# A change to a kernel

A Trainium2 kernel in raw Bass. Each change is traced through the code before it is run; then its result is given, and at the end why.

## The inputs

From the reference program:

~~~python
D_MODEL = 2048
BATCH = 1
SEQ = 512
DEPTH = 1
N_MIXERS = 4
N_SWA = (DEPTH + 3) // N_MIXERS
N_RWKV = (DEPTH + 2) // N_MIXERS
N_MLSTM = (DEPTH + 1) // N_MIXERS
N_FOX = DEPTH // N_MIXERS
SWA_HEAD_DIM = 64
SWA_HEADS = D_MODEL // SWA_HEAD_DIM
SWA_KV_HEADS = SWA_HEADS // 8
SWA_GROUP = SWA_HEADS // SWA_KV_HEADS
SWA_WIDTH = SWA_HEADS * SWA_HEAD_DIM
SWA_KV_WIDTH = SWA_KV_HEADS * SWA_HEAD_DIM
SWA_IN = 2 * SWA_WIDTH + 2 * SWA_KV_WIDTH
SWA_WINDOW = 128
SWA_BLOCK = 128
REL_BUCKETS = 32
REL_MAX_DIST = 128
RWKV_HEAD_DIM = 64
RWKV_HEADS = D_MODEL // RWKV_HEAD_DIM
RWKV_DECAY_LORA = 96
RWKV_AAA_LORA = 96
RWKV_N_MIX = 6
MLSTM_HEADS = 8
MLSTM_V_DIM = D_MODEL // MLSTM_HEADS
MLSTM_QK_DIM = MLSTM_V_DIM // 2
MLSTM_QK_WIDTH = MLSTM_HEADS * MLSTM_QK_DIM
MLSTM_V_WIDTH = MLSTM_HEADS * MLSTM_V_DIM
MLSTM_IN = 2 * MLSTM_QK_WIDTH + 3 * MLSTM_V_WIDTH + 2 * MLSTM_HEADS
MLSTM_CHUNK = 128
FOX_HEAD_DIM = 64
FOX_HEADS = D_MODEL // FOX_HEAD_DIM
FOX_BLOCK = 128
def setup_inputs(seed=0):
    out = dict(first_inputs(seed))
    for name, value in second_inputs(seed + 1).items():
        if name != "x":
            out[name + "_2"] = value
    return out
def setup_inputs(seed=0):
    import zlib
    import numpy as np
    out = dict(_drawn_inputs(seed))
    spreads = {}
    factors = {'swa_norm': 4.499,
     'swa_q_gain': 8.0,
     'swa_k_gain': 8.0,
     'swa_sinks': 8.0,
     'norm_w_2': 3.905,
     'q_norm_w_2': 8.0,
     'k_norm_w_2': 7.46,
     'lambda_q1_2': 4.056,
     'lambda_k1_2': 2.952,
     'subln_w_2': 8.0}
    for name, (base, spread) in spreads.items():
        noise = np.random.default_rng([zlib.crc32(name.encode()), seed]).standard_normal(out[name].shape)
        drawn = base * np.exp(spread * noise) if base else spread * noise
        out[name] = __import__('jax').numpy.asarray(drawn.astype(out[name].dtype))
    for name, factor in factors.items():
        out[name] = (out[name] * factor).astype(out[name].dtype)
    return out
~~~

## The kernel

This version passes the check below. Parts that the changes do not touch are left out, as marked.

~~~python
import math
from contextlib import ExitStack
import numpy as np
import concourse.bass as bass
from concourse import mybir
P = 128
TOK = 512
META = 16
ALL = META + TOK
D = 2048
KC = D // P
NB = TOK // P
QTR = KC // 4
POINTS = 8
HEADS, KV, HD = 32, 4, 64
# ... lines 16 to 18 left out
UNITS = 4
BUCKETS, MAX_DIST = 32, 128
REL_COLS = 3 * P - 1
# ... lines 22 to 46 left out
    before = (k < m).astype(f)
# ... lines 48 to 69 left out
def build(nc, x, rel_bias, norm1, w_in1, q_gain1, k_gain1, sinks, w_out1, meta, norm2, w_in2, q_gain2, k_gain2,
          lq1, lk1, lq2, lk2, subln, w_out2, c_mats, c_rope, c_causal, c_strict, c_rel, rel_rows, x1, out):
    with ExitStack() as ctx:
        def sb(name, shape, dt=F32, scope=ctx):
            return scope.enter_context(nc.sbuf_tensor(name, shape, dt))
        def sem(name):
            return ctx.enter_context(nc.semaphore(name))
# ... lines 77 to 81 left out
        mixed = sb("mixed", [P, KC, TOK])
        rows = mixed[:, :, :].rearrange("p (t a) n -> p t (a n)", t=NB)
        mats = sb("mats", [P, 4, P])
        ident, head_ones, ones, before = (mats[:, i, :] for i in range(4))
# ... lines 86 to 90 left out
        eps = sb("eps", [P, 2])
        chain_raw = sb("chain_raw", [P, ALL])
        shared = ExitStack()
        qd = sb("qd", [P, 2, TOK], F32R, scope=shared)
        shared.close()
        chain_sq = sb("chain_sq", [P, ALL])
        chain_rs = sb("chain_rs", [P, ALL])
        gate_e = sb("gate_e", [P, TOK])
        shared = ExitStack()
        gate_raw = sb("gate_raw", [P, TOK], scope=shared)
        y_col = sb("y_col", [P, TOK], scope=shared)
        shared.close()
        shared = ExitStack()
        kd_h = sb("kd_h", [P, 2, TOK], F32R, scope=shared)
        shared.close()
        lk_l = sb("lk_l", [P, TOK], F32R)
        later_h = sb("later_h", [P, TOK], F32R)
        one = ExitStack()
        rel = ExitStack()
        relw = sb("relw", [BUCKETS, HEADS], scope=rel)
# ... lines 111 to 130 stand in the diff
        two = ctx
        rope = sb("rope", [P, 2, ALL], scope=two)
        causal = sb("causal", [P, ALL], scope=two)
        rs2 = sb("rs2", [P, ALL], scope=two)
# ... lines 135 to 150 left out
        shared = ExitStack()
        pT2 = sb("pT2", [P, TOK], scope=shared)
        strict = pT2[:, 0:3 * P].rearrange("p (n m) -> p n m", n=3)
        shared.close()
        lk_h = sb("lk_h", [P, TOK], F32R, scope=two)
        shared = ExitStack()
        kd_l = sb("kd_l", [P, 2, TOK], F32R, scope=shared)
        shared.close()
# ... lines 159 to 169 left out
        G = ps("G", [P, 4, TOK])
        S = ps("S", [P, 2, TOK])
        T = ps("T", [P, TOK])
        O = ps("O", [P, TOK])
        raw_in = [sem(f"raw_in{i}") for i in range(2)]
        raw_late = [sem(f"raw_late{i}") for i in range(2)]
        sbq_in = sem("sbq_in")
        mats_in, c_in, c2_in, m_in, x_in = sem("mats_in"), sem("c_in"), sem("c2_in"), sem("m_in"), [sem(f"x_in{t}") for t in range(NB)]
        sets_ok = sem("sets_ok")
        w_hi, w_lo, tile_done = sem("w_hi"), sem("w_lo"), sem("tile_done")
        sq_act, sq_dve, rs_done, diag_ok, rs1_mm, rs1_ok = (
            sem(n) for n in ("sq_act", "sq_dve", "rs_done", "diag_ok", "rs1_mm", "rs1_ok"))
        gain_in, gain_t, gain_ok = sem("gain_in"), sem("gain_t"), sem("gain_ok")
        t_done, x_hi, x_lo = sem("t_done"), sem("x_hi"), sem("x_lo")
        meta_rows, meta_t, meta_f, meta_hi, meta_lo = (
# ... lines 185 to 199 stand in the diff
        sq_col, sq_sum, chunk_free, n2_stat, n2_rs = (
            sem(n) for n in ("sq_col", "sq_sum", "chunk_free", "n2_stat", "n2_rs"))
        m_sq, m_ssq, m_rs = (sem(n) for n in ("m_sq", "m_ssq", "m_rs"))
        e_raw = sem("e_raw")
        y_in, y_raw, y_t, y_sum, y_out = ([sem("y_in0"), sem("y_in1")], sem("y_raw"), sem("y_t"), sem("y_sum"),
                                          [sem("y_out0"), sem("y_out1")])
        lam_mid, lam_ok = sem("lam_mid"), sem("lam_ok")
        used = {n: sem("used_" + n) for n, *_ in TILES2}
        n_evict = sem("n_evict")
        n_raw, n_stat, n_ln, n_rs, n_kn, n_rot, n_mid = (
            sem(n) for n in ("n_raw", "n_stat", "n_ln", "n_rs", "n_kn", "n_rot", "n_mid"))
        v_raw, v_t = sem("v_raw"), sem("v_t")
        e_gate = sem("e_gate")
        d_sm, d_smn, d_min, d_s, d_neg, d_exp, d_mid, d_w, d_t, d_pT, d_pv, d_tm, d_ptm, d_pvm = (
            sem("d_" + n) for n in ("sm", "smn", "min", "s", "neg", "exp", "mid", "w", "t", "pT", "pv", "tm",
                                    "ptm", "pvm"))
        d_sq, d_stat, d_ln, d_rs, d_norm, d_out = (sem("d_" + n) for n in ("sq", "stat", "ln", "rs", "norm", "out"))
        b_z, b_abs, b_e, b_ln, b_sp, b_lk, b_c, b_a, b_pv, b_zero, b_sum, b_kh, b_kl, b_lh, b_ll, b_out = (
            sem("b_" + n) for n in ("z", "abs", "e", "ln", "sp", "lk", "c", "a", "pv", "zero", "sum", "kh", "kl", "lh", "ll",
                                    "out"))
        exact_ok = sem("exact_ok")
        df_hi, df_lo = sem("df_hi"), sem("df_lo")
        def after(eng, s, value):
            if not isinstance(value, int) or value > 0:
                eng.wait_ge(s, value)
# ... lines 225 to 231 left out
        ds = bass.ds
# ... lines 233 to 248 left out
        SWA_T = {7: 0, 9: 1, 11: 2, 13: 3}
# ... lines 250 to 259 left out
        def _(sp):
            def weights(tile, slot, w_v, col):
                for part, s in enumerate((raw_in[slot], raw_late[slot])):
                    c = slice(part * KC // 2, part * KC // 2 + KC // 2)
                    after(sp, w_lo, 4 * (tile - 2) + 2 * part + 2)
                    sp.dma_start(raw[:, slot, c, :], w_v[:, c, ds(col, P)]).then_inc(s, 16)
# ... lines 266 to 339 left out
        def _(pool):
# ... lines 341 to 368 left out
            def sinks_of(i, g):
                u = 4 * i + g
                after(pool, a_es, 8 * (u - 1))
                pool.tensor_copy(sink_u[:, g % 2, :, :], sink[:, :, ds(8 * g + 2 * i, 2)]).then_inc(sinku_ok, 1)
# ... lines 373 to 380 left out
            pool.wait_ge(a_out, 8 * UNITS)
            pool.dma_start(metar[:, :], meta).then_inc(m_in, 16)
            pool.dma_start(strict, c_strict.rearrange("k p m -> p k m")).then_inc(m_in, 16)
            for n, v in enumerate((lq1, lk1, lq2, lk2)):
                pool.dma_start(lamv[:, n, :], v.rearrange("(a n) -> a n", a=1).broadcast_to([P, HD])).then_inc(m_in, 16)
            pool.dma_start(rope[:, :, :], c_rope.rearrange("k p m -> p k m")).then_inc(c2_in, 16)
            pool.dma_start(causal[:, :], c_causal).then_inc(c2_in, 16)
            def sb_query_weights(h):
                after(pool, w_lo, 4 * (T_HEAD + 8 * h + SBQ - 2) + 4)
                pool.dma_start(raw[:, 0, :, :], w2_v[:, :, ds(P * h, P)]).then_inc(sbq_in, 16)
# ... lines 391 to 394 left out
        def _(pe):
# ... lines 396 to 415 left out
            def x_bank(c):
                return S[:, c % 2, :] if c % 4 < 2 else G[:, c % 4, :]
# ... lines 418 to 431 left out
            pe.transpose(T[:, 0:2 * KC], gain_rows, ident[0:2 * KC, 0:2 * KC]).then_inc(gain_t, 1)
            for c in range(4):
                x_transpose_in(c)
            def first_factors():
                pe.wait_ge(diag_ok, NB)
                for t in range(NB):
                    mm = pe.matmul(O[:, P * t:P * t + P], ones, diag[:, t, :], start=True, stop=True)
                mm.then_inc(rs1_mm, 1)
                pe.wait_ge(c_in, 16 * 12)
# ... lines 441 to 447 stand in the diff
                if g == KV // 2:
                    pe.wait_ge(rel_ok, 1)
                else:
                    pe.wait_ge(kv_v, 2)
                for t in range(NB):
                    mm = pe.transpose(T[:, P * t:P * t + P], chain_raw[:, P * t:P * t + P], ident)
                mm.then_inc(kv_t, 1)
            for g in range(KV):
                def at_point(p, g=g):
                    if g == 1 and p == 3:
                        first_factors()
                    if 0 < g <= KV // 2 and p == 5:
                        key_stat(g - 1)
                    if g > KV // 2 and p == 5:
                        value_transpose(g - 1)
                if g == 1:
                    pe.wait_ge(x_lo, KC)
# ... lines 465 to 471 stand in the diff
                mm.then_inc(q_stat, 1)
            def swa_scores(u, g, j):
                a, width = (0, P) if j == 0 else (P * (j - 1), 2 * P)
                if j == 0:
                    after(pe, q_lo, 2 * u + 2)
                    pe.wait_ge(kv_lo, 2 * KV)
                after(pe, a_ev, 4 * u + j - 1)
                for hh in range(2):
                    q_block = qs[:, hh, P * j:P * j + P]
                    dst = S[:, j % 2, 2 * P * hh:2 * P * hh + width]
                    pe.matmul(dst, q_block, kh2[:, g, a:a + width], start=True, stop=False)
                    mm = pe.matmul(dst, q_block, kl2[:, g, a:a + width], start=False, stop=True)
# ... lines 484 to 490 stand in the diff
                        b = 2 * s + hh
# ... lines 492 to 498 stand in the diff
                elif j == 2:
                    after(pe, a_out, 2 * u)
# ... lines 501 to 509 stand in the diff
                    swa_stat(u)
                if m in SWA_T:
                    swa_transpose(u, SWA_T[m])
                if m in SWA_S:
# ... lines 514 to 516 left out
            def swa_window(i, g, attend):
                u, gp = 4 * i + g, window(i, g)[1]
                def query_step(p):
                    if attend:
                        swa_step(u - 1, gp, 8 + p)
# ... lines 522 to 533 stand in the diff
                swa_window(0, g, attend=g > 0)
            for i in range(1, UNITS):
                for g in range(KV):
                    swa_window(i, g, attend=True)
            for m in range(8, 16):
                swa_step(4 * UNITS - 1, 3, m)
            def x_transpose(c, half):
                after(pe, r_in[half], 8 * (c - half) + 16)
                after(pe, r_col, c)
                src = chain_sq if half else chain_raw
                for t in range(NB):
                    mm = pe.transpose(T[:, P * t:P * t + P], src[:, P * t:P * t + P], ident)
                mm.then_inc(r_t, 1)
            def meta_transpose():
                pe.wait_ge(meta_rows, 1)
                pe.wait_ge(a_out, 8 * UNITS)
                for c in range(KC):
                    mm = pe.transpose(O[:, META * c:META * c + META], metar[:, P * c:P * c + P], ident[0:META, 0:META])
                mm.then_inc(meta_t, 1)
            def out1_tile(i, half, last=False):
                c = 2 * i + half
                first = isinstance(c, int) and c == 0
                if first:
# ... lines 557 to 563 stand in the diff
                        x_transpose(c, half)
                    if p == 6 and isinstance(c, int) and c == 2:
                        meta_transpose()
                gemm(T_OUT1 + c, half, [G[:, half, :]], PLAIN, at_point,
                     (lambda k: pe.wait_ge(split_lo, k + 1)) if first else None, chunk_free if last else None)
# ... lines 569 to 576 left out
            def out_transpose(c, half):
                src = chain_rs if half else y_col
                after(pe, y_raw, c + 1)
                after(pe, y_sum, c)
                for t in range(NB):
                    mm = pe.transpose(T[:, P * t:P * t + P], src[:, P * t:P * t + P], ident)
# ... lines 583 to 612 left out
            def value_rows(two, count, first, rest):
# ... lines 614 to 616 left out
                pe.transpose(G[0:META, two[1], 0:P], chain_raw[:, rest:rest + META], ident).then_inc(v_t, 1)
# ... lines 618 to 677 left out
            def sb_step(h, m):
# ... lines 679 to 690 left out
                if m in SB_C:
# ... lines 692 to 695 left out
                    masked, of = sb_mask(n)
# ... lines 697 to 753 left out
        def _(act):
# ... lines 755 to 771 left out
            def split(pair, slot, quarter, loaded):
# ... lines 773 to 778 left out
                A(wh[:, slot, q, :], raw[:, slot, q, :], ACT.Copy).then_inc(w_hi, 1)
# ... lines 780 to 782 left out
            def x_bank(c):
                return S[:, c % 2, :] if c % 4 < 2 else G[:, c % 4, :]
            def x_hi_of(c):
                act.wait_ge(t_done, c + 1)
                A(xh[:, c, META:ALL], x_bank(c), ACT.Copy, scale=gnorm[:, 0, c:c + 1]).then_inc(x_hi, 1)
# ... lines 788 to 806 left out
            A(rstd[:, 0, 0:NB], ssq[:, 0, 0:NB], ACT.Ln, bias=eps[:, 0:1], scale=1.0 / D).then_inc(rs_done, 1)
            act.wait_ge(rs_done, 1)
            A(rstd[:, 0, 0:NB], rstd[:, 0, 0:NB], ACT.Exp, scale=-0.5).then_inc(rs_done, 1)
            act.wait_ge(rs1_mm, 1)
# ... lines 811 to 827 stand in the diff
                        key_square(g - 1)
                    if m == 6 and g <= KV // 2:
# ... lines 830 to 837 stand in the diff
                if isinstance(u, int) and u == 0:
                    act.wait_ge(rs1_mm, 1)
                act.wait_ge(kv_stat, KV // 2)
                after(act, q_stat, u)
                A(chain_sq[:, 0:TOK], G[:, 0, :], ACT.Square).then_inc(q_sq, 1)
                for hh in range(2):
                    A(qs[HD * hh:HD * hh + HD, hh, :], G[HD * hh:HD * hh + HD, 0, :], ACT.Copy).then_inc(q_hi, 1)
            def q_rstd(u):
                after(act, q_var, u + 1)
                A(rq[:, 1, :], rq[:, 0, :], ACT.Ln).then_inc(q_ln, 1)
                after(act, q_ln, u + 1)
                after(act, a_ev, 4 * u)
                A(rq[:, 1, :], rq[:, 1, :], ACT.Exp, scale=-0.5).then_inc(q_rs, 1)
            def swa_evict(u, j):
                width = P if j == 0 else 2 * P
                after(act, a_s, 4 * u + j + 1)
# ... lines 854 to 856 left out
                after(act, a_t, 4 * u + j - 1)
                for hh in range(2):
                    n = 2 * j + hh
                    mm = A(p1[:, 2 * (j % 2) + hh, 0:width], S[:, j % 2, 2 * P * hh:2 * P * hh + width], ACT.Copy,
                           scale=rq[:, 1, n:n + 1])
                mm.then_inc(a_ev, 1)
            def swa_exp(u, g, j):
                width = P if j == 0 else 2 * P
                for hh in range(2):
                    n = 2 * j + hh
                    p = p1[:, 2 * (j % 2) + hh, 0:width]
                    after(act, a_neg, 8 * u + n + 1)
                    A(p, p, ACT.Exp, bias=st1[:, n, 0:1], scale=-1.0, accum_out=st1[:, n, 1:2]).then_inc(a_exp, 1)
                    after(act, sinku_ok, u + 1)
                    A(st1[:, n, 2:3], sink_u[:, g % 2, 1, hh:hh + 1], ACT.Exp, bias=st1[:, n, 0:1]).then_inc(a_es, 1)
            def swa_pT(u, j):
                width = 2 * P if j == 0 else 4 * P
# ... lines 874 to 879 stand in the diff
                A(gate_e[:, :], gate_in[:, :], ACT.Exp, scale=-1.0).then_inc(g_act, 1)
                after(act, g_act, 3 * u + 1)
                A(gate_e[:, :], gate_e[:, :], ACT.Ln, bias=1.0).then_inc(g_act, 1)
            def gate_sigmoid(u):
                after(act, g_act, 3 * u + 2)
                A(gate_e[:, :], gate_e[:, :], ACT.Exp, scale=-1.0).then_inc(g_act, 1)
            def swa_step(u, g, m):
                if m == 0:
                    q_split(u)
                if m == 2:
# ... lines 890 to 895 stand in the diff
                    swa_exp(u, g, SWA_S[m - 2])
                if m == 9:
                    gate_exp(u)
                if m == 11:
                    gate_sigmoid(u)
            def swa_window(i, g, attend):
                u = 4 * i + g
# ... lines 903 to 908 stand in the diff
                    swa_step(u, g, m)
                    if m % 2 == 0:
                        split(T_UNIT // 2 + u + 1, 0, m // 2, unit_loaded(u + 1, 0))
            for g in range(KV):
                swa_window(0, g, attend=g > 0)
            for i in range(1, UNITS):
                for g in range(KV):
                    swa_window(i, g, attend=True)
            for m in range(8, 16):
                swa_step(4 * UNITS - 1, 3, m)
            def mixed_hi():
                for c in range(KC):
                    A(xh[:, c, META:ALL], mixed[:, c, :], ACT.Copy).then_inc(split_hi, 1)
            def x_column(c, half):
                after(act, r_t, c + 1)
                after(act, x1_sum, c - 1)
                A((gate_e if half else chain_rs)[:, 0:TOK], T[:, :], ACT.Copy).then_inc(r_col, 1)
            def x1_square(c, half):
                after(act, x1_sum, c + 1)
                after(act, sq_sum, c - 1)
                A((y_col if half else gate_raw)[:, :], mixed[:, ds(c, 1), :].rearrange("p a n -> p (a n)"),
                  ACT.Square).then_inc(sq_col, 1)
            def x1_hi(c):
                act.wait_ge(chunk_free, c + 1) if c < KC - 1 else act.wait_ge(tile_done, T_OUT1 + KC)
                act.wait_ge(x1_sum, c + 1)
                A(xh[:, c, META:ALL], mixed[:, c, :], ACT.Copy, scale=gnorm[:, 1, c:c + 1]).then_inc(x_hi, 1)
# ... lines 935 to 949 left out
            def meta_rstd():
                act.wait_ge(m_ssq, 1)
                r = rstd[0:META, 1, 0:1]
                A(r, ssq[0:META, 1, 2:3], ACT.Ln, bias=eps[0:META, 0:1], scale=1.0 / D).then_inc(m_rs, 1)
                act.wait_ge(m_rs, 1)
                A(r, r, ACT.Exp, scale=-0.5).then_inc(m_rs, 1)
            def second_constants():
                act.wait_ge(lam_mid, 2)
                A(lam[:, 2:4], lam[:, 0:2], ACT.Exp).then_inc(lam_mid, 1)
                for n, m in enumerate((ident, strict[:, 0, :], strict[:, 1, :], strict[:, 2, :])):
                    A(exact[:, n, :], m, ACT.Copy).then_inc(exact_ok, 1)
            def meta_hi_part():
                act.wait_ge(meta_f, 1)
                A(xh[:, :, 0:META], later[:, 0:META * KC].rearrange("p (c m) -> p c m", c=KC), ACT.Copy).then_inc(meta_hi, 1)
            act.wait_ge(tile_done, T_OUT1)
            act.wait_ge(a_out, 8 * UNITS)
# ... lines 966 to 989 left out
            def finish(h, ti, p):
                name, _, two, _ = TILES2[ti]
                if name in ("dfq", "dfk"):
                    count = 2 * h + ti + 1
                    if p == 0:
# ... lines 995 to 997 left out
                        width = ALL if ti else TOK
                        A(chain_sq[:, 0:width], chain_raw[:, 0:width], ACT.Square).then_inc(n_raw, 1)
                    if p == 3:
# ... lines 1001 to 1005 left out
                        width = TOK if ti == 0 else ALL
                        A(chain_rs[:, 0:width], chain_rs[:, 0:width], ACT.Exp, scale=-0.5).then_inc(n_rs, 1)
                    if p == 5:
                        buf, width = (dfk, ALL) if ti else (dfq, TOK)
# ... lines 1010 to 1034 left out
            def df_split(h, p):
                if p == 3:
                    after(act, used["dfq"], h + 1)
                    after(act, used["dfk"], h + 1)
                    for c in range(2):
                        lo, hi = HD * c, HD * c + HD
                        A(qd[lo:hi, c, :], dfq[lo:hi, :], ACT.Copy).then_inc(df_hi, 1)
                if p in (4, 5):
                    after(act, b_c, 5 * h)
                    c = p - 4
                    lo, hi = HD * c, HD * c + HD
                    for to in (lo, HD - lo):
                        A(kd_h[to:to + HD, c, :], dfk[lo:hi, META:ALL], ACT.Copy).then_inc(df_hi, 1)
                if p == 6:
                    after(act, d_sm, h)
                    for c in range(2):
                        lo, hi = HD * c, HD * c + HD
                        for to in (lo, HD - lo):
                            A(kd_m[to:to + HD, c, 0, :], dfk[lo:hi, 0:META], ACT.Copy).then_inc(df_hi, 1)
            def df_step(h, m):
                if m in DF_EXP:
                    n = DF_EXP[m]
                    j = n // 2
                    width = META + P * (j + 1)
# ... lines 1059 to 1168 left out
        def _(dve):
            V = nc.vector
            def split(pair, slot, quarter):
                dve.wait_ge(w_hi, 4 * (2 * pair + slot) + quarter + 1)
                q = slice(QTR * quarter, QTR * quarter + QTR)
                V.tensor_tensor(wl[:, slot, q, :], raw[:, slot, q, :], wh[:, slot, q, :].bitcast(F32),
                                ALU.subtract).then_inc(w_lo, 1)
            V.memset(ssq[:, :, :], 1.0)
            V.memset(eps[:, 0:1], EPS)
            V.memset(eps[:, 1:2], SUBLN_EPS).then_inc(sets_ok, 1)
            def row_sum(t):
                V.tensor_tensor_reduce(kl2[:, :, :].rearrange("p a b -> p (a b)"), rows[:, t, :], rows[:, t, :], 1.0, 0.0,
                                       ALU.mult, ALU.add, ssq[:, 0, t:t + 1]).then_inc(sq_dve, 1)
            def x_bank(c):
                return S[:, c % 2, :] if c % 4 < 2 else G[:, c % 4, :]
            def x_lo_of(c):
                dve.wait_ge(x_hi, c + 1)
                V.scalar_tensor_tensor(out=xl[:, c, META:ALL], in0=x_bank(c), scalar=gnorm[:, 0, c:c + 1],
                                       in1=xh[:, c, META:ALL].bitcast(F32), op0=ALU.mult,
                                       op1=ALU.subtract).then_inc(x_lo, 1)
            dve.wait_ge(gain_t, 1)
            V.tensor_copy(gnorm[:, :, :].rearrange("p n c -> p (n c)"), T[:, 0:2 * KC]).then_inc(gain_ok, 1)
# ... lines 1191 to 1203 left out
            for t in range(NB):
                V.tensor_scalar(diag[:, t, :], ident, rstd[:, 0, t:t + 1], None, ALU.mult).then_inc(diag_ok, 1)
            V.tensor_scalar(row_eps[:, :], ssq[:, 0, 0:NB], EPS / D, EPS * EPS, ALU.mult, ALU.add)
            dve.wait_ge(c_in, 16 * 12)
            V.tensor_tensor(gains[:, 1:2], gains[:, 1:2], gains[:, 0:1], ALU.mult)
            V.tensor_scalar(gains[:, 2:3], gains[:, 2:3], HD ** -0.5, None, ALU.mult)
            V.tensor_scalar(gains[:, 4:5], gains[:, 4:5], 1.0 - LAM_INIT, None, ALU.mult)
            V.tensor_scalar(sink[:, 0, :], sink[:, 1, :], -1.0, None, ALU.mult).then_inc(sink_ok, 1)
            dve.wait_ge(rel_mm, 1)
            V.scalar_tensor_tensor(out=relb[:, :], in0=T[0:HEADS, 0:REL_COLS], scalar=HD ** 0.5, in1=relc[:, 1, :],
                                   op0=ALU.mult, op1=ALU.add).then_inc(rel_ok, 1)
            def kv_evict(g):
                dve.wait_ge(tile_done, g + 1)
                dve.wait_ge(rs1_ok, 1)
                if 0 < g <= KV // 2:
                    dve.wait_ge(kv_n, g)
                elif g:
# ... lines 1221 to 1227 stand in the diff
                                       in1=chain_rs[:, 0:TOK], op0=ALU.mult, op1=ALU.mult).then_inc(kv_n, 1)
            def key_split(c):
                for a in range(2):
                    g, lo, hi = 2 * c + a, HD * a, HD * a + HD
                    for half in range(2):
                        dve.wait_ge(kv_hi, 2 * g + 1 + half)
                        V.tensor_tensor(kl2[HD * half:HD * half + HD, g, :], qn[lo:hi, :], kh2[lo:hi, g, :].bitcast(F32),
                                        ALU.subtract).then_inc(kv_lo, 1)
# ... lines 1236 to 1243 stand in the diff
                        kv_evict(g - 1)
                    if m == 7:
                        if g <= KV // 2:
                            key_finish(g - 1)
                            key_split(g - 1)
# ... lines 1249 to 1252 left out
            def swa_bias(i, u, g, j):
                width = P if j == 0 else 2 * P
# ... lines 1255 to 1257 left out
                after(dve, a_ev, 4 * u + j + 1)
                for hh in range(2):
                    n = 2 * j + hh
                    p = p1[:, 2 * (j % 2) + hh, 0:width]
# ... lines 1262 to 1267 stand in the diff
                    n = 2 * j + hh
# ... lines 1269 to 1291 stand in the diff
                V.tensor_tensor(sg1[:, :], gate_in[:, :], gate_e[:, :], ALU.mult).then_inc(g_ok, 1)
            def gate_evict(u):
                after(dve, tile_done, T_UNIT + 2 * u + 2)
                after(dve, g_ok, u)
                V.tensor_tensor(gate_in[:, :], G[:, 1, :], rs1[:, :], ALU.mult).then_inc(g_ev, 1)
            def swa_step(i, u, g, m):
                if m == 0:
                    for hh in range(2):
                        lo, hi = HD * hh, HD * hh + HD
                        after(dve, q_hi, 2 * u + 1 + hh)
                        V.tensor_tensor(qs[HD - lo:P - lo, hh, :], G[lo:hi, 0, :], qs[lo:hi, hh, :].bitcast(F32),
                                        ALU.subtract).then_inc(q_lo, 1)
                if m == 2:
                    after(dve, q_stat, u + 1)
                    after(dve, q_ln, u)
                    of = lambda t: t.rearrange("p (j h) -> p j h", j=NB)
# ... lines 1308 to 1313 stand in the diff
                    swa_bias(i, u, g, SWA_S[m - 1])
                if m == 8:
                    gate_evict(u)
                if m == 12:
# ... lines 1318 to 1320 left out
            def swa_window(i, g, attend):
                u = 4 * i + g
                ip, gp = window(i, g)
                for m in range(8):
                    if attend:
                        swa_step(ip, u - 1, gp, 8 + m)
                    elif m == 3:
                        kv_evict(KV - 1)
                    elif m == 7:
# ... lines 1330 to 1336 left out
            for g in range(KV):
                swa_window(0, g, attend=g > 0)
            for i in range(1, UNITS):
# ... lines 1340 to 1343 left out
            def mixed_lo(base):
                for c in range(KC):
                    dve.wait_ge(split_hi, base + c + 1)
                    V.tensor_tensor(xl[:, c, META:ALL], mixed[:, c, :], xh[:, c, META:ALL].bitcast(F32),
                                    ALU.subtract).then_inc(split_lo, 1)
            def x1_add(c, half):
# ... lines 1350 to 1353 left out
                V.tensor_tensor(mixed[:, ds(c, 1), :].rearrange("p a n -> p (a n)"), G[:, half, :],
                                (gate_e if half else chain_rs)[:, 0:TOK], ALU.add).then_inc(x1_sum, 1)
            def x1_squares(c, half):
# ... lines 1357 to 1360 left out
                else:
                    dve.wait_ge(sq_sum, c)
                    V.tensor_tensor(x1_sq[:, :], x1_sq[:, :], sq, ALU.add).then_inc(sq_sum, 1)
            def x1_lo(c):
                dve.wait_ge(x_hi, KC + c + 1)
                V.scalar_tensor_tensor(out=xl[:, c, META:ALL], in0=mixed[:, c, :], scalar=gnorm[:, 1, c:c + 1],
                                       in1=xh[:, c, META:ALL].bitcast(F32), op0=ALU.mult,
                                       op1=ALU.subtract).then_inc(x_lo, 1)
# ... lines 1369 to 1375 left out
            def meta_scale():
                dve.wait_ge(m_sq, 2)
                V.tensor_tensor(ssq[0:META, 1, 2:3], ssq[0:META, 1, 0:1], ssq[0:META, 1, 1:2], ALU.add).then_inc(m_ssq, 1)
                dve.wait_ge(m_rs, 2)
                V.tensor_scalar(metar, metar, rstd[0:META, 1, 0:1], None, ALU.mult).then_inc(meta_rows, 1)
                V.memset(rs2[:, 0:META], 1.0)
            def lambda_of():
                for n in range(2):
                    V.tensor_tensor_reduce(lamv[:, 2 * n, :], lamv[:, 2 * n, :], lamv[:, 2 * n + 1, :], 1.0, 0.0,
                                           ALU.mult, ALU.add, lam[:, n:n + 1]).then_inc(lam_mid, 1)
# ... lines 1386 to 1429 left out
            def finish(h, ti, p):
                name, _, two, _ = TILES2[ti]
                if name in ("dfq", "dfk"):
                    count = 2 * h + ti + 1
                    buf = dfk if ti else dfq
                    width = ALL if ti else TOK
# ... lines 1436 to 1474 left out
            def df_split(h, p):
                if p == 4:
                    for c in range(2):
                        lo, hi = HD * c, HD * c + HD
# ... lines 1479 to 1481 left out
                if p in (5, 6):
                    c = p - 5
                    lo, hi = HD * c, HD * c + HD
# ... lines 1485 to 1488 left out
                if p == 7:
                    for c in range(2):
                        lo, hi = HD * c, HD * c + HD
# ... lines 1492 to 1495 left out
            def df_step(h, m):
# ... lines 1497 to 1504 left out
                if m in DF_S:
                    n = DF_S[m]
                    width = P * (n // 2 + 1)
# ... lines 1508 to 1515 left out
                if m in DF_W:
                    j = DF_W[m]
                    width = META + P * (j + 1)
# ... lines 1519 to 1541 left out
            def sb_step(h, m):
# ... lines 1543 to 1555 left out
                if m in SB_LK:
# ... lines 1557 to 1565 left out
                    masked, of = sb_mask(n)
# ... lines 1567 to 1650 left out
~~~

## The check

Each version is built for the chip and then run in the instruction-level simulator with its race detector on. The run must end, and the outputs must be finite and agree with the reference within bounds. A version can fail by a data race, a semaphore race, a deadlock, NaN or inf, wrong values, a read of memory that it has not written, or a refusal by the build. The simulator fills memory that was never written with NaN and refuses most reads of bytes that still belong to an earlier tile.

## Change 1, to the kernel above

~~~diff
--- before.py
+++ after.py
@@ -111,20 +111,23 @@
         relc = sb("relc", [BUCKETS, 2, REL_COLS], scope=rel)
         rel.close()
         p1 = sb("p1", [P, 4, 2 * P], scope=one)
-        relb = sb("relb", [HEADS, REL_COLS], scope=one)
         sink = sb("sink", [P, 2, HEADS], scope=one)
         sink_u = sb("sink_u", [P, 2, 2, 2], scope=one)
         bias = sb("bias", [P, 2, 2, 2 * P], scope=one)
         kh2 = sb("kh2", [P, KV, TOK], F32R, scope=one)
         kl2 = sb("kl2", [P, KV, TOK], F32R, scope=one)
-        v2 = sb("v2", [P, KV, NB, 2, HD], scope=one)
-        qn = sb("qn", [P, TOK], scope=one)
+        v2 = sb("v2", [P, KV, NB, 2, HD], F32R, scope=one)
+        shared = ExitStack()
+        qn = sb("qn", [P, TOK], scope=shared)
+        shared.close()
+        pT1_l = sb("pT1_l", [P, 2, 4 * P], F32R, scope=one)
         qs = sb("qs", [P, 2, TOK], F32R, scope=one)
         sg1 = sb("sg1", [P, TOK], scope=one)
-        pT1 = sb("pT1", [P, 2, 4 * P], scope=one)
+        pT1 = sb("pT1", [P, 2, 4 * P], F32R, scope=one)
         st1 = sb("st1", [P, 8, 8], scope=one)
         rq = sb("rq", [P, 2, 2 * NB], scope=one)
         rs1, gate_in = gate_raw, y_col
+        relb = mixed[0:HEADS, KC - 1, 0:REL_COLS]
         gain_rows = gate_e[0:2 * KC, 0:P]
         diag = sg1[:, :].rearrange("p (t n) -> p t n", t=NB)
         one.close()
@@ -185,15 +188,16 @@
             sem(n) for n in ("meta_rows", "meta_t", "meta_f", "meta_hi", "meta_lo"))
         rel_mm, rel_ok, rel_out = sem("rel_mm"), sem("rel_ok"), sem("rel_out")
         sink_ok, sinku_ok, bias_in = sem("sink_ok"), sem("sinku_ok"), [sem(f"bias_in{i}") for i in range(2)]
-        kv_raw, kv_stat, kv_ln, kv_rs, kv_n, kv_t, kv_v, kv_hi, kv_lo = (
-            sem(n) for n in ("kv_raw", "kv_stat", "kv_ln", "kv_rs", "kv_n", "kv_t", "kv_v", "kv_hi", "kv_lo"))
+        kv_act, kv_stat, kv_n, kv_t, kv_v, kv_hi, kv_lo = (
+            sem(n) for n in ("kv_act", "kv_stat", "kv_n", "kv_t", "kv_v", "kv_hi", "kv_lo"))
         kv_ev = sem("kv_ev")
         q_sq, q_stat, q_var, q_ln, q_rs, q_hi, q_lo = (
             sem(n) for n in ("q_sq", "q_stat", "q_var", "q_ln", "q_rs", "q_hi", "q_lo"))
         g_ev, g_act, g_ok = sem("g_ev"), sem("g_act"), sem("g_ok")
         a_ev = sem("a_ev")
-        a_s, a_neg, a_exp, a_es, a_mid, a_p, a_t, a_pT, a_pv, a_out = (
-            sem(n) for n in ("a_s", "a_neg", "a_exp", "a_es", "a_mid", "a_p", "a_t", "a_pT", "a_pv", "a_out"))
+        a_s, a_neg, a_exp, a_es, a_mid, a_p, a_t, a_pT, a_pl, a_pv, a_fold, a_out = (
+            sem(n) for n in ("a_s", "a_neg", "a_exp", "a_es", "a_mid", "a_p", "a_t", "a_pT", "a_pl", "a_pv", "a_fold",
+                             "a_out"))
         split_hi, split_lo = sem("split_hi"), sem("split_lo")
         r_in, r_t, r_col, x1_sum, x1_out = ([sem("r_in0"), sem("r_in1")], sem("r_t"), sem("r_col"), sem("x1_sum"),
                                             sem("x1_out"))
@@ -441,7 +445,7 @@
                 pe.wait_ge(gain_ok, 1)
                 pe.matmul(T[0:HEADS, 0:REL_COLS], relw[:, :], relc[:, 0, :], start=True, stop=True).then_inc(rel_mm, 1)
             def key_stat(c):
-                pe.wait_ge(kv_raw, c + 1)
+                pe.wait_ge(kv_act, 3 * c + 1)
                 pe.matmul(G[:, c, :], head_ones, chain_sq[:, 0:TOK], start=True, stop=True).then_inc(kv_stat, 1)
             def value_transpose(g):
                 pe.wait_ge(kv_ev, g + 1)
@@ -465,7 +469,7 @@
                 gemm(T_KV + g, g % 2, [G[:, g, :]], PLAIN, at_point, next_chunk if g == 0 else None)
             def swa_stat(u):
                 after(pe, q_sq, u + 1)
-                after(pe, a_pT, 4 * u)
+                after(pe, a_pl, 4 * u)
                 for j in range(NB):
                     mm = pe.matmul(G[:, 2, 2 * j:2 * j + 2], chain_sq[:, P * j:P * j + P], head_ones[:, 0:P:HD],
                                    start=True, stop=True)
@@ -484,7 +488,7 @@
                 mm.then_inc(a_s, 1)
             def swa_transpose(u, j):
                 after(pe, a_p, 8 * u + 2 * j + 2)
-                after(pe, a_pT, 4 * u + j - 1)
+                after(pe, a_pl, 4 * u + j - 1)
                 dst = G[:, 2, :] if j % 2 else T[:, :]
                 for s in range(1 if j == 0 else 2):
                     for hh in range(2):
@@ -492,7 +496,7 @@
                         mm = pe.transpose(dst[:, P * b:P * b + P], p1[:, 2 * (j % 2) + hh, P * s:P * s + P], ident)
                 mm.then_inc(a_t, 1)
             def swa_values(u, g, j):
-                after(pe, a_pT, 4 * u + j + 1)
+                after(pe, a_pl, 4 * u + j + 1)
                 if j == 0:
                     pe.wait_ge(kv_v, KV)
                     after(pe, a_out, 2 * u - 1)
@@ -501,9 +505,10 @@
                 dst = (G[:, 3, :] if j >= 2 else O[:, :])[:, 2 * P * (j % 2):2 * P * (j % 2) + 2 * P]
                 blocks = [0] if j == 0 else [j - 1, j]
                 for s, b in enumerate(blocks):
-                    mm = pe.matmul(dst, v2[:, g, b, :, :].rearrange("p a n -> p (a n)"),
-                                   pT1[:, j % 2, 2 * P * s:2 * P * s + 2 * P], start=(s == 0),
-                                   stop=(s == len(blocks) - 1))
+                    for part in (pT1, pT1_l):
+                        mm = pe.matmul(dst, v2[:, g, b, :, :].rearrange("p a n -> p (a n)"),
+                                       part[:, j % 2, 2 * P * s:2 * P * s + 2 * P], start=(s == 0 and part is pT1),
+                                       stop=(s == len(blocks) - 1 and part is pT1_l))
                 mm.then_inc(a_pv, 1)
             def swa_step(u, g, m):
                 if m == 2:
@@ -522,12 +527,12 @@
                     elif p == 5:
                         value_transpose(KV - 1)
                 if isinstance(u, int) and u < 2:
-                    pe.wait_ge(kv_ln, u + 1)
+                    pe.wait_ge(kv_act, 3 * u + 2)
                 after(pe, q_lo, 2 * u)
                 after(pe, q_sq, u)
                 gemm(T_UNIT + 2 * u, 0, [G[:, 0, :]], PLAIN, query_step)
                 if isinstance(u, int) and u == 0:
-                    pe.wait_ge(kv_ln, 2)
+                    pe.wait_ge(kv_act, 5)
                 after(pe, g_ev, u)
                 gemm(T_UNIT + 2 * u + 1, 1, [G[:, 1, :]], PLAIN, lambda p: swa_step(u, g, p))
             for g in range(KV):
@@ -557,7 +562,7 @@
                     pe.wait_ge(q_lo, 2 * 4 * UNITS)
                     pe.wait_ge(q_sq, 4 * UNITS)
                     pe.wait_ge(g_ev, 4 * UNITS)
-                    pe.wait_ge(a_pT, 4 * 4 * UNITS)
+                    pe.wait_ge(a_pl, 4 * 4 * UNITS)
                 after(pe, x1_sum, c - 1)
                 def at_point(p):
                     if p == 4:
@@ -811,17 +816,22 @@
             A(rs1[:, :], O[:, :], ACT.Copy).then_inc(rs1_ok, 1)
             def key_square(c):
                 act.wait_ge(kv_ev, c + 1)
-                A(chain_sq[:, 0:TOK], chain_raw[:, 0:TOK], ACT.Square).then_inc(kv_raw, 1)
+                A(chain_sq[:, 0:TOK], chain_raw[:, 0:TOK], ACT.Square).then_inc(kv_act, 1)
             def key_rstd(c):
                 act.wait_ge(kv_stat, c + 1)
-                A(chain_rs[:, 0:TOK], G[:, c, :], ACT.Ln, bias=eps[:, 0:1], scale=1.0 / HD).then_inc(kv_ln, 1)
-                act.wait_ge(kv_ln, c + 1)
-                A(chain_rs[:, 0:TOK], chain_rs[:, 0:TOK], ACT.Exp, scale=-0.5).then_inc(kv_rs, 1)
+                A(chain_rs[:, 0:TOK], G[:, c, :], ACT.Ln, bias=eps[:, 0:1], scale=1.0 / HD).then_inc(kv_act, 1)
+                act.wait_ge(kv_act, 3 * c + 2)
+                A(chain_rs[:, 0:TOK], chain_rs[:, 0:TOK], ACT.Exp, scale=-0.5).then_inc(kv_act, 1)
             def key_split(c):
                 act.wait_ge(kv_n, c + 1)
                 for a in range(2):
                     for half in (a, 1 - a):
                         A(kh2[HD * half:HD * half + HD, 2 * c + a, :], qn[HD * a:HD * a + HD, :], ACT.Copy).then_inc(kv_hi, 1)
+            def value_high(v):
+                act.wait_ge(kv_t, v + 1)
+                for a in range(2):
+                    A(v2[:, 2 * v + a, :, 0:1, :], T[:, :].rearrange("p (t a n) -> p t a n", t=NB, a=2)[:, :, a:a + 1, :],
+                      ACT.Copy).then_inc(kv_hi, 1)
             for g in range(1, KV):
                 for m in range(POINTS):
                     if m == 4 and g <= KV // 2:
@@ -830,8 +840,8 @@
                         key_rstd(g - 1)
                     if m % 2 == 0:
                         split((g + 1) // 2, (g + 1) % 2, m // 2, kv_loaded(g + 1))
-                    if m == 7 and g <= KV // 2:
-                        key_split(g - 1)
+                    if m == 7:
+                        key_split(g - 1) if g <= KV // 2 else value_high(0)
             def q_split(u):
                 after(act, tile_done, T_UNIT + 2 * u + 1)
                 after(act, a_s, 4 * u)
@@ -874,6 +884,10 @@
                 after(act, a_t, 4 * u + j + 1)
                 after(act, a_pv, 4 * u + j - 1)
                 A(pT1[:, j % 2, 0:width], (G[:, 2, :] if j % 2 else T[:, :])[:, 0:width], ACT.Copy).then_inc(a_pT, 1)
+            def swa_fold(u, half):
+                after(act, a_pv, 4 * u + 2 * half + 2)
+                after(act, a_out, 2 * u + half)
+                A(chain_rs[0:HD, 0:TOK], (G[HD:P, 3, :] if half else O[HD:P, :]), ACT.Copy).then_inc(a_fold, 1)
             def gate_exp(u):
                 after(act, g_ev, u + 1)
                 after(act, g_ok, u)
@@ -890,6 +904,8 @@
                     q_rstd(u)
                 if m in SWA_T:
                     swa_pT(u, SWA_T[m])
+                if m in (12, 15):
+                    swa_fold(u, m // 15)
                 if m in SWA_S:
                     swa_evict(u, SWA_S[m])
                 if m - 2 in SWA_S:
@@ -903,6 +919,8 @@
                 for m in range(8):
                     if attend:
                         swa_step(u - 1, window(i, g)[1], 8 + m)
+                    elif m == 7:
+                        value_high(1)
                     if m % 2 == 0:
                         split(T_UNIT // 2 + u, 1, m // 2, unit_loaded(u, 1))
                 for m in range(8):
@@ -1221,7 +1239,7 @@
                     dve.wait_ge(kv_t, g - KV // 2)
                 V.tensor_tensor(chain_raw[:, 0:TOK], G[:, g, :], rs1[:, :], ALU.mult).then_inc(kv_ev, 1)
             def key_finish(c):
-                dve.wait_ge(kv_rs, c + 1)
+                dve.wait_ge(kv_act, 3 * c + 3)
                 if c:
                     dve.wait_ge(kv_lo, 4 * c)
                 V.scalar_tensor_tensor(out=qn[:, :], in0=chain_raw[:, 0:TOK], scalar=gains[:, 1:2],
@@ -1236,8 +1254,10 @@
             def value_rows(v):
                 dve.wait_ge(kv_t, v + 1)
                 for a in range(2):
-                    V.tensor_copy(v2[:, 2 * v + a, :, :, :], T[:, :].rearrange("p (t a n) -> p t a n", t=NB, a=2)[:, :, a:a + 1, :]
-                                  .broadcast_to([P, NB, 2, HD])).then_inc(kv_v, 1)
+                    g = 2 * v + a
+                    dve.wait_ge(kv_hi, 2 * KV + 2 * v + 2)
+                    V.tensor_tensor(v2[:, g, :, 1:2, :], T[:, :].rearrange("p (t a n) -> p t a n", t=NB, a=2)[:, :, a:a + 1, :],
+                                    v2[:, g, :, 0:1, :].bitcast(F32), ALU.subtract).then_inc(kv_v, 1)
             for g in range(1, KV):
                 for m in range(POINTS):
                     if m == 3:
@@ -1262,6 +1282,12 @@
                     V.tensor_tensor_reduce(p, p, bias[:, g % 2, hh, 2 * P - width:2 * P], -HD ** -0.5,
                                            sink_u[:, g % 2, 0, hh:hh + 1], ALU.add, ALU.min,
                                            st1[:, n, 0:1]).then_inc(a_neg, 1)
+            def swa_low(u, j):
+                width = 2 * P if j == 0 else 4 * P
+                after(dve, a_pT, 4 * u + j + 1)
+                after(dve, a_pv, 4 * u + j - 1)
+                V.tensor_tensor(pT1_l[:, j % 2, 0:width], (G[:, 2, :] if j % 2 else T[:, :])[:, 0:width],
+                                pT1[:, j % 2, 0:width].bitcast(F32), ALU.subtract).then_inc(a_pl, 1)
             def swa_scale(u, j):
                 width = P if j == 0 else 2 * P
                 for hh in range(2):
@@ -1269,23 +1295,26 @@
                     p = p1[:, 2 * (j % 2) + hh, 0:width]
                     after(dve, a_es, 8 * u + n + 1)
                     V.tensor_tensor(st1[:, n, 3:4], st1[:, n, 1:2], st1[:, n, 2:3], ALU.add).then_inc(a_mid, 1)
-                    after(dve, a_mid, 16 * u + 2 * n + 1)
+                    after(dve, a_mid, 18 * u + 2 * n + 1)
                     V.reciprocal(st1[:, n, 4:5], st1[:, n, 3:4]).then_inc(a_mid, 1)
-                    after(dve, a_mid, 16 * u + 2 * n + 2)
+                    after(dve, a_mid, 18 * u + 2 * n + 2)
                     V.tensor_scalar(p, p, st1[:, n, 4:5], None, ALU.mult).then_inc(a_p, 1)
             def swa_out(i, u, g, half):
+                after(dve, a_fold, 2 * u + half + 1)
+                src = (G[:, 3, :] if half else O[:, :]).rearrange("p (b a n) -> p b a n", b=2, a=2)
+                low = chain_rs[:, 0:TOK].rearrange("p (b a n) -> p b a n", b=2, a=2)
+                of = lambda t: t.rearrange("p (b n) -> p b n", b=2)
+                cols = slice(2 * P * half, 2 * P * half + 2 * P)
+                for hh in range(2):
+                    mm = V.tensor_tensor(
+                        of(mixed[HD * hh:HD * hh + HD, 4 * g + i, cols]),
+                        src[0:HD, :, hh:hh + 1, :].rearrange("p b a n -> p b (a n)"),
+                        low[0:HD, :, hh:hh + 1, :].rearrange("p b a n -> p b (a n)"), ALU.add)
+                mm.then_inc(a_mid, 1)
                 after(dve, g_ok, u + 1)
-                after(dve, a_pv, 4 * u + 2 * half + 2)
-                src = (G[:, 3, :] if half else O[:, :]).rearrange("p (b a n) -> p b a n", b=2, a=2)
-                for hh in range(2):
-                    lo, hi = HD * hh, HD * hh + HD
-                    of = lambda t: t.rearrange("p (b n) -> p b n", b=2)
-                    mm = V.tensor_tensor(
-                        of(mixed[lo:hi, ds(4 * g + i, 1), 2 * P * half:2 * P * half + 2 * P]
-                           .rearrange("p a n -> p (a n)")),
-                        src[lo:hi, :, hh:hh + 1, :].rearrange("p b a n -> p b (a n)"),
-                        of(sg1[lo:hi, 2 * P * half:2 * P * half + 2 * P]), ALU.mult)
-                mm.then_inc(a_out, 1)
+                after(dve, a_mid, 18 * u + 17 + half)
+                V.tensor_tensor(mixed[:, 4 * g + i, cols], mixed[:, 4 * g + i, cols], sg1[:, cols],
+                                ALU.mult).then_inc(a_out, 1)
             def gate_finish(u):
                 after(dve, g_act, 3 * u + 3)
                 after(dve, a_out, 2 * u)
@@ -1308,6 +1337,8 @@
                     V.scalar_tensor_tensor(out=of(rq[:, 0, :]), in0=of(G[:, 2, 0:2 * NB]), scalar=1.0 / HD,
                                            in1=row_eps[:, :].rearrange("p (j a) -> p j a", a=1).broadcast_to([P, NB, 2]),
                                            op0=ALU.mult, op1=ALU.add).then_inc(q_var, 1)
+                if m in SWA_T:
+                    swa_low(u, SWA_T[m])
                 if m - 3 in SWA_S:
                     swa_scale(u, SWA_S[m - 3])
                 if m - 1 in SWA_S:
~~~

### Trace

1. The diff, in order.
 - Buffers: `relb` moves from its own tile to `mixed[0:HEADS, KC-1, 0:383]`. `v2` and `pT1` become F32R. `qn` goes to a closed `shared` stack, so `pT1_l` (F32R, 4 KiB) starts at its address.
 - Semaphores: `kv_raw/kv_ln/kv_rs` merge into `kv_act`, and `a_pl` and `a_fold` are new.
 - PE: `key_stat` and the window waits use `kv_act`. `swa_stat`, `swa_transpose`, `swa_values` and `out1_tile` use `a_pl`. Values run twice, over `pT1` and `pT1_l`.
 - ACT: `value_high` writes v2 half 0 and increments `kv_hi`. `swa_fold` copies the upper PSUM half of O or G3 to `chain_rs[0:HD]`.
 - DVE: `value_rows` subtracts; `swa_low` is new; `swa_scale` counts 18 per unit; `swa_out` adds the halves, then multiplies by `sg1`.

2. `kv_act` counts. Each c adds square, Ln, Exp: 3c+1, 3c+2, 3c+3, all ACT increments in program order. `key_stat(c)` waits 3c+1 (c=0: 1; c=1: 4). `key_finish` waits 3c+3 (3, 6). The window waits are 2 for u=0 and 5 for u=1, and 5 before the u=0 gate tile into G1, whose Ln read is c=1's: 5. The counts agree.

3. Space. `qn` was 2 KiB and `relb` about 1.5 KiB; both leave, and `pT1_l` brings 4 KiB. Growth is about 0.5 KiB inside scope `one`. The total cannot be formed from the printed lines.

4. `qn` and `pT1_l` overlap. The last `qn` reads are ACT `key_split(1)` and DVE `key_split(1)` (`kv_lo` to 8). The first `pT1_l` write is DVE `swa_low(0, 0)` at m=7 of unit 0. DVE runs its own `key_split(1)` earlier in order, and that waited for `kv_hi`, so ACT's reads finished. DVE's own reads complete before: `swa_low` waits `a_pT`, after `a_t`, after `a_p`, after scores that waited `kv_lo, 2*KV` = 8. It closes.

5. `kv_hi`. Key splits give 4 each, 8 after two. `value_high(v)` adds 2, giving 10 and 12. DVE `value_rows` waits `2*KV + 2*v + 2` = 10, 12. `key_split` on DVE waits 2g+1+half, at most 8. No other ACT increments appear.

6. Value order. `value_transpose(0)` is c=g-1 at g=3, p=5, so `value_transpose(2)` waits `kv_ev` 3 and gives `kv_t` 1. ACT `value_high(0)` at g=3, m=7 waits `kv_t` 1. `value_transpose(KV-1)` at window 0, p=5 waits `kv_v` 2 and gives `kv_t` 2, then `value_high(1)` at m=7 waits 2. DVE calls `value_rows` at m=7 on the same pattern. ACT's `split` calls before m=7 need only weights and an earlier `tile_done`. No cycle is seen.
 The T bank: ACT reads T and then DVE reads it after `kv_hi`, so no collision. The next PE write to T is `value_transpose` (after `kv_v` 2) or `swa_transpose(0,0)`. Does the latter wait for `kv_v`? It waits `a_p` 2, whose DVE `swa_scale` follows `value_rows(1)` in DVE order. The last value read of T on DVE precedes it on an engine that is FIFO, and `swa_scale`'s increments come later. That order holds.

7. `value_high` shape: output `v2[:, g, :, 0:1, :]` is [P, NB, 1, HD] and input [P, t, 1, n] matches. The bitcast of F32R to F32 on a strided view keeps element size. The low part is written to half 1 as F32R by DVE, and the high part by ACT, so matmul operands are both rounded.
 The matmul has lhsT = v2 high (columns 0..63) and low (64..127), so output rows 0..63 are high·p and rows 64..127 low·p. Both parts of p are accumulated. The folded sum is (vh+vl)(ph+pl). The product is right.
 Are `v2`'s block columns a then n contiguous? Yes, [2, HD] is 128 columns.

8. `relb` in `mixed`. `mixed` chunk 15 also lies in `rows[:, t]`: t=3 covers chunks 12..15, since `rows` splits KC as (t a). `relb` occupies partitions 0..31, chunk 15, columns 0..382. Its write by DVE follows `rel_mm`, which comes after `first_factors`, PE waiting `diag_ok` NB. The x rows are read by row sums and by PE transposes into `x_bank`. The write comes at `rel_mm`, issued in `first_factors` at g=1, p=3. `pe.wait_ge(x_lo, KC)` at g==1 means all transposes done. Row squares: `diag_ok` follows the rstd. These reads are over.
 Readers of `relb`: a DMA to `rel_rows` (`rel_out`), then the bias is read from DRAM. First write to chunk 15 of `mixed`: `4*g+i` = 15 at g=3, i=3, unit 15. The `bias_in` for unit 15 needs `rel_rows`, so the last store has ended. The start partition is 0.
 Does PE's T reuse wait `rel_ok`? `value_transpose(2)` does at g == KV//2.

9. `swa_low(u, j)`. SWA_T = {7:0, 9:1, 11:2, 13:3}. At DVE step m it waits `a_pT` 4u+j+1, then reads T/G2 and writes `pT1_l`. DVE at m=7 waits ACT `swa_pT` at m=7, which waits `a_t`, which waits `a_p` 8u+2. `swa_scale(0)` has m-3 in SWA_S. `swa_low` now precedes `swa_scale` within a step. SWA_S is not printed, but `m - 1 in SWA_S` gives bias and `m == 2` evicts use; j=0 must be scaled by m=6.
 The question is whether scale j falls at the same m as T j. PE in step m issues `swa_stat` if m==2, then `swa_transpose`, then scores. PE order places transpose before scores at each step. With transposes at 7, 9, 11, 13, SWA_S at 3, 5, 7, 9 gives scale at 6, 8, 10, 12. ACT evict at S, exp at S+2 = 5, 7, 9, 11. That fits transposes one step after scale. If SWA_S were 4, 6, 8, 10, scale would be at m=7, 9 and `swa_low` before it would deadlock. `x in SWA_S` with the j==2 wait for `a_out` does not decide it; the line is left out. The deliberate spacing favours 3, 5, 7, 9.

10. ACT order. At m=12, `swa_fold(u, 0)` waits `a_pv` 4u+2 and `a_out` 2u; at m=15, `a_pv` 4u+4, `a_out` 2u+1. PE issues `swa_values` at steps not printed, after T; j=1 near 10 or 11 and j=3 near 14 or 15. `swa_values(u,.,1)` needs `a_pl` 4u+2, made at DVE m=9. `a_out` 2u was the previous unit's last. In ACT m=15, `a_out` 2u+1 comes from DVE `swa_out(.,0)`, at m=12 or 13 after `gate_finish`. `gate_finish` waits `g_act` 3u+3, made at ACT m=11. `swa_fold(u,0)` at 12 needs neither. No cycle appears.

11. `a_mid` counts per unit: scale gives 2 per n for 8 n = 16, and `swa_out` adds 2, so 18.
 Does half 0's `a_mid` come after all scales? `swa_scale` for j=3 is at m=12 under step 9's spacing. The call at m=12 is `gate_finish`, and `swa_out` half 0 follows `swa_scale`, since it comes at m=13. So half 0 gets 18u+17 and half 1 gets 18u+18, matching 17+half. Scale waits 18u+2n+1 agree.

12. The fold's bank safety. ACT copies O[64:128] while DVE may be on another bank; DVE waits `a_fold` before reading O[0:64]. PE's next write to O for j=0 of unit u+1 waits `a_out` 2u+1 (`2*(u+1) - 1`), and G3 for j==2 waits `a_out` 2(u+1). `swa_out`'s PSUM read precedes `a_out` through `a_mid`. Half 0 and half 1 of `swa_out` both use `chain_rs`; the fold for half 1 waits `a_out` 2u+1, after the low read.
 `chain_rs` in the first windows: the `key_finish(1)` read precedes. In `out1_tile`, ACT `x_column` writes `chain_rs` after `r_t`, whose source DMAs follow the last `a_out`; the x transposes come after unit 15's steps in PE order. ACT's write follows `r_t` 1, and that transpose waits `r_in`. Is DVE's read of `chain_rs` for unit 15, half 1 ordered before? `mixed` must be complete before `mixed_hi`, so ACT waits for `a_out` 8*UNITS = 32 first: `act.wait_ge(a_out, 8 * UNITS)` is printed. It closes.

13. Operands of `swa_out`: in0 is PSUM partitions 0..63 and in1 SBUF partitions 0..63, one PSUM input only, output at partition 0 or 64. The multiply has `mixed` and `sg1` both at partition 0. The source layout is (b, a, n): b two blocks, a = head, n = 128, as the removed code had it. The output is 64 x (2, 128). `4*g + i` replaced `ds(4*g+i, 1)`; the old `ds` form suits loop-variable i, but the printed loops are Python `for i in range(1, UNITS)`, so integer indexing is sound there.
 `low` is `chain_rs` F32, written 64 partitions from 64..127 to 0..63, a quadrant-aligned shift.

14. `swa_low` reads T while ACT may read G2, different banks, after `a_pT`. PE rewrites T for j+2 only after `a_pl` 4u+j+1 (`a_pl, 4*u + j - 1` for j'=j+2 gives 4u+j+1). `swa_stat(u+1)` writes G2 after `a_pl` 4(u+1). `pT1_l` reuse waits `a_pv` 4u+j-1.
 DVE's read of G2 in `rq` follows `q_stat`.

15. Weighed. Counts, banks and reuse all close. The riskiest new access is `swa_low` reading T and G2 after ACT and writing over `qn`, closed by `after(dve, a_pT, 4 * u + j + 1)` and the `a_pl` waits on PE. The residual risks are the unprinted SWA_S spacing and a small growth in space. The forecast is that it passes.

Verdict before the run: it passes the check (chance of passing: 77 in 100).

### Result

The version passed the check. It also gave the right result on a Trainium2 chip.

## Why change 1 passed

A near version failed with a data race:

~~~text
PsumBankConflict: PSUM bank conflict (core 0): DVE READ(T) and the earlier Activation READ(T) both use PSUM bank 6, partitions 0-31, and nothing orders them: the earlier instruction is Activation instruction #59 and engine DVE is only synchronized with Activation instructions through #58.
Prior Instruction I-6555 : ACT Activation out=[dt.float32r@v2_set+512:[[2048, 128], [128, 4], [1, 64]]] in=[dt.float32@T_set+64:[[512, 128], [128, 4], [1, 64]], 0, 1, 0] func=ActivationFunctionType.Copy  update:S[kv_hi]++1
[cut]
~~~

From that version to this one:

~~~diff
--- before.py
+++ after.py
@@ -1256,5 +1256,5 @@
                 for a in range(2):
                     g = 2 * v + a
-                    dve.wait_ge(kv_hi, 2 * KV + g + 1)
+                    dve.wait_ge(kv_hi, 2 * KV + 2 * v + 2)
                     V.tensor_tensor(v2[:, g, :, 1:2, :], T[:, :].rearrange("p (t a n) -> p t a n", t=NB, a=2)[:, :, a:a + 1, :],
                                     v2[:, g, :, 0:1, :].bitcast(F32), ALU.subtract).then_inc(kv_v, 1)
~~~

The easiest place to break is the shared read of the value transposes in bank T. `value_high(v)` has ACT make two copies out of `T`, one per `a`, each adding 1 to `kv_hi`. `value_rows(v)` then has DVE subtract out of the same `T`.

The key splits leave `kv_hi` at 8, so the copies bring it to 9 and 10 for v=0, and to 11 and 12 for v=1. The line `dve.wait_ge(kv_hi, 2 * KV + 2 * v + 2)` asks for 10 and 12. DVE therefore starts only after both ACT reads of that bank have completed.

The near version waited for `2 * KV + g + 1`. At g=0 that is 9, which covers the copy DVE consumes but not the next one. Its message fits exactly: the prior Activation writes `v2_set+512`, which is g=1, reads `T_set+64`, which is a=1, and increments `kv_hi`. DVE is synchronized only one instruction earlier, through #58.

The data dependency was met in both versions; the bank was not protected. The message states the conflict for two reads. The Trainium skill's PSUM page says two engines may not access one bank and quadrant at once, reads against reads included, and that reads colliding this way mostly return wrong data. On PE's side, T is rewritten for the second value pair only after `pe.wait_ge(kv_v, 2)`.

The trace in hindsight. Steps 5 and 6 decide it: `kv_hi` waits of 10 and 12 cover both ACT copies before DVE reads `T`. Step 6 says only "after `kv_hi`" and does not ask whether the second copy is covered; the count in step 5 supplies that. Step 15 names `swa_low` as riskiest, while the near version broke at `value_rows`.

Step 6 is false in "`value_transpose(0)` is c=g-1 at g=3": the call there is `value_transpose(2)`, as its next words say.

Left-out lines carried the `value_rows` call points in step 6, the `SWA_S` spacing in step 9, the `swa_values` and `swa_out` points in steps 10 and 11, and the space total in step 3. The result settles that the build fits and no deadlock occurs, but does not print the spacing.

To carry over. When a change makes a second engine read a PSUM bank and quadrant that another engine reads in several instructions, check that the wait count covers the last of those reads, not just the one that produces the operand.
